# A change to a kernel

A Trainium2 kernel in raw Bass. Each change is traced through the code before it is run; then its result is given, and at the end why.

## The inputs

From the reference program:

~~~python
D_MODEL = 1024
BATCH = 1
SEQ = 128
DEPTH = 2
DEC_BATCH = 1
DEC_SEQ = 1024
PAST_LEN = 128
GRID_W = 64
CHUNK = 64
EPS = 1e-6
HEAD_DIM = 64
D_MIX = D_MODEL
HG_W = D_MIX // 4
SSD_W = D_MIX // 2
RET_W = D_MIX - HG_W - SSD_W
HG_HEADS = HG_W // HEAD_DIM
HG_DK = HEAD_DIM
HG_DV = HEAD_DIM
SSD_HEADS = SSD_W // HEAD_DIM
SSD_P = HEAD_DIM
SSD_N = 64
SSD_GROUPS = 2
SSD_CONV = 3
SSD_CONV_CH = SSD_W + 2 * SSD_GROUPS * SSD_N
RET_HEADS = RET_W // HEAD_DIM
RET_DK = HEAD_DIM
RET_DV = HEAD_DIM
RET_BWD_OFFSET = 0.5
ROPE_BASE = 10000.0
HG_COLS = 5 * HG_W
SSD_COLS = SSD_W + SSD_CONV_CH + 2 * SSD_HEADS
RET_COLS = 4 * RET_W
D_IN = HG_COLS + SSD_COLS + RET_COLS
N_EXPERTS = 16
EC_CAPACITY_FACTOR = 2
D_EXPERT = 512
kernel_name = "hybrid_diffusion_ctx_prefix_step"
_drawn_inputs = setup_inputs
def setup_inputs(seed: int = 0) -> dict:
    key = jax.random.key(seed)
    ks = iter(jax.random.split(key, 32))
    f32 = jnp.float32
    def nrm(shape, scale):
        return jax.random.normal(next(ks), shape, f32) * scale
    L, D = DEPTH, D_MODEL
    dt0 = jnp.exp(jax.random.uniform(next(ks), (L, 2, SSD_HEADS), f32, math.log(1e-3), math.log(1e-1)))
    a0 = jax.random.uniform(next(ks), (L, 2, SSD_HEADS), f32, 1.0, 16.0)
    return {
        "x_prompt": nrm((BATCH, SEQ, D), 1.0),
        "x_sample": nrm((DEC_BATCH, DEC_SEQ, D), 1.0),
        "state_hgrn": nrm((DEC_BATCH, L, 2, HG_HEADS, HG_DK, HG_DV), 0.5),
        "state_ssd": nrm((DEC_BATCH, L, 2, SSD_HEADS, SSD_N, SSD_P), 0.5),
        "state_ret": nrm((DEC_BATCH, L, 2, RET_HEADS, RET_DK, RET_DV), 0.5),
        "c": nrm((DEC_BATCH, D), 1.0),
        "c_ctx": nrm((D,), 1.0),
        "norm1_g": 1.0 + nrm((L, D), 0.02),
        "norm2_g": 1.0 + nrm((L, D), 0.02),
        "final_g": 1.0 + nrm((D,), 0.02),
        "w_ada": nrm((L, D, 6 * D), D ** -0.5),
        "b_ada": nrm((L, 6 * D), 0.02),
        "w_in": nrm((L, D, D_IN), D ** -0.5),
        "w_out": nrm((L, D_MIX, D), D_MIX ** -0.5),
        "hg_lb": nrm((L, 2, HG_W), 1.0),
        "hg_norm_g": 1.0 + nrm((L, HG_W), 0.02),
        "ssd_conv_w": nrm((L, SSD_CONV, SSD_CONV_CH), SSD_CONV ** -0.5),
        "ssd_conv_b": nrm((L, SSD_CONV_CH), 0.02),
        "ssd_dt_bias": dt0 + jnp.log(-jnp.expm1(-dt0)),
        "ssd_a_log": jnp.log(a0),
        "ssd_d": 1.0 + nrm((L, SSD_HEADS), 0.1),
        "ssd_norm_g": 1.0 + nrm((L, SSD_W), 0.02),
        "ret_norm_g": 1.0 + nrm((L, RET_W), 0.02),
        "w_router": nrm((L, D, N_EXPERTS), D ** -0.5),
        "w_gate": nrm((L, N_EXPERTS, D, D_EXPERT), D ** -0.5),
        "w_up": nrm((L, N_EXPERTS, D, D_EXPERT), D ** -0.5),
        "w_down": nrm((L, N_EXPERTS, D_EXPERT, D), D_EXPERT ** -0.5),
    }
def setup_inputs(seed=0):
    import zlib
    import numpy as np
    out = dict(_drawn_inputs(seed))
    spreads = {}
    factors = {'state_hgrn': 8.0,
     'state_ret': 2.705,
     'final_g': 7.878,
     'hg_norm_g': 13.807,
     'ssd_norm_g': 8.226,
     'ret_norm_g': 14.285,
     'norm2_g': 2.903}
    for name, (base, spread) in spreads.items():
        noise = np.random.default_rng([zlib.crc32(name.encode()), seed]).standard_normal(out[name].shape)
        drawn = base * np.exp(spread * noise) if base else spread * noise
        out[name] = jnp.asarray(drawn.astype(out[name].dtype))
    for name, factor in factors.items():
        out[name] = (out[name] * factor).astype(out[name].dtype)
    return out
~~~

## The kernel

This version passes the check below. Parts that the changes do not touch are left out, as marked.

~~~python
import math
from contextlib import ExitStack
import numpy as np
import concourse.bass as bass
from concourse import mybir
F32 = mybir.dt.float32
U8 = mybir.dt.uint8
U32 = mybir.dt.uint32
ALU = mybir.AluOpType
ACT = mybir.ActivationFunctionType
AX = mybir.AxisListType.X
P = 128
# ... lines 13 to 29 left out
NL = 7
# ... lines 31 to 47 left out
def shape_constants():
# ... lines 49 to 55 left out
    masks = np.zeros((P, NL, P), np.float32)
    for lev in range(NL):
        half = P >> (lev + 1)
        mid = t // (2 * half) * 2 * half + half
        masks[:, lev] = (r // (2 * half) == t // (2 * half)) & ((r < mid) != (t < mid))
    for d in range(2):
        for h in range(4):
            lg = math.log1p(-(2.0 ** (-5.0 - 0.5 * d - h)))
            c[:, C_RM + h * P:C_RM + (h + 1) * P] += np.exp(lg * np.abs(t - r)) * ((r <= t) if d == 0 else (r >= t))
            rows = slice(64 * (h % 2), 64 * (h % 2) + 64)
            o = C_RQ + (d * 2 + h // 2) * P
            c[rows, o:o + P] = np.exp(lg * (t + 1 if d == 0 else P - t))
            c[:, C_RK + d * 4 + h] = np.exp(lg * (127 - i if d == 0 else i))
            c[rows, C_RT + d * 2 + h // 2] = np.exp(lg * P)
# ... lines 70 to 80 left out
    return c.astype(np.float32), masks.reshape(P, NL * P)
# ... lines 82 to 84 left out
    def by(self, n, i=None):
        return n * self.k + ((i - self.k if i is not None else 0) + self.start)
    def before(self, n):
        return n * self.k + (1 - self.k)
def trunk(nc, x_prompt, x_sample, state_hgrn, state_ssd, state_ret, c, c_ctx, norm1_g, norm2_g, final_g,
# ... lines 90 to 93 left out
    with ctx:
# ... lines 95 to 104 left out
        lev_mask = sb("lev_mask", [P, NL, P], U8)
# ... lines 106 to 129 left out
        work = sb("work", [P, WORK])
        def carve(start=0):
            at = [start]
            def take(*shape):
                n = int(np.prod(shape))
                assert at[0] + n <= WORK, (at[0], n, WORK)
                v = work[:, at[0]:at[0] + n]
                at[0] += n
                if len(shape) > 1:
                    names = "abcd"[:len(shape)]
                    v = v.rearrange(f"p ({' '.join(names)}) -> p {' '.join(names)}", **dict(zip(names, shape)))
                return v
            return take
        bank = ctx.enter_context(nc.psum_tensor("bank", [P, 8, 512], F32))
        signals, sem = {}, {}
        def by(name, n, i=None):
            return signals[name].by(n, i)
        def before(name, n):
            return signals[name].before(n)
        W_BLOCKS = {"A": [(W_Q, 512)], "B": [(W_F, 512)], "G": [(W_G, 256), (W_DT, 16)], "U": [(W_X, 768)],
                    "V": [(W_RV, 256), (W_RG, 256)], "Z": [(W_Z, 512)], "K": [(W_RQ, 512)]}
        p_w, W_SEM = {}, {}
        take = carve()
        for tag in "ABG":
            p_w[tag] = take(DC, sum(w for _, w in W_BLOCKS[tag]))
        take_late = carve()
        for tag in "ZK":
            p_w[tag] = take_late(DC, 512)
        spare = take_late(DC * (512 + 512 + 272) - 2 * DC * 512)
        for tag in "UV":
            p_w[tag] = take(DC, sum(w for _, w in W_BLOCKS[tag]))
        W_END = DC * (512 + 512 + 272 + 768 + 512)
        slots_f = take(8, NT + 1, HD)
        slots_b = take(8, NT + 1, HD)
        st_f = slots_f.rearrange("p b s v -> p s b v")
        st_b = slots_b.rearrange("p b s v -> p s b v")
        S_END = W_END + 2 * 8 * (NT + 1) * HD
        gate_row = work[:, WORK - 4 * D:WORK].rearrange("p (a b c) -> p a b c", a=2, b=2)
        take = carve(DC * (512 + 512 + 272 + 768))
        a_slab = [take(DC, D) for _ in range(2)]
        a_rows = take(P)
        a_lb = take(DEPTH, 512)
        a_mask = take(NL * P)
        a_lbt = take(4, 512)
        a_lbs = take(DEPTH, 2, 512)
        a_row = take(2 * D)[0:2, :]
        take = carve(W_END)
        p_x = take(D)
        p_xn = take(D)
        h_q = take(2 * P)
        h_kk = take(2 * P)
        h_Q = take(2, 2 * P)
        h_K = take(2, 2 * P)
        h_o = take(256)
        take = carve(W_END + 10 * (NT + 1) * HD)
        h_kb = take(512)
        h_ah = take(4, P)
# ... lines 187 to 192 stand in the diff
        h_tot = [take(3, 2 * P >> i) for i in range(NL + 1)]
        p_h = [take(DC, P) for _ in range(2)]
        p_slab = take(DC, M_STEP)
        p_row = [take(M_STEP) for _ in range(2)]
        h_gate = take(256)
        h_lb = carve(WORK - 1024)(2, 512)
        z_h2 = spare[:, 0:2 * D].rearrange("p (i c t) -> p i c t", i=2, c=DC)
        take = carve(S_END)
        z_h = [z_h2[:, 0], z_h2[:, 1], take(DC, P)]
        l_u = [take(UC, P + 2) for _ in range(2)]
        l_c = take(UC, P)
        l_in = take(512)
        l_r1 = take(512)
        l_r2 = take(512)
        l_rot = take(512)
        l_rqk = take(4, P)
        l_rkb = take(512)
        l_ar = take(4, P)
        l_bc = take(2, 2, P)
        l_pr = take(2, 8, P)
        l_at = take(2, 8, P)
        l_tm = take(5, P)
        l_v1 = take(2, 512)
        l_v2 = take(2, 512)
        l_sk = take(512)
        l_o = take(768)
        l_gate = take(768)
        l_rv = take(256)
        l_qe = take(5, P)
        l_s = l_at.rearrange("p d h t -> p (d h t)")[:, 0:4 * NT * 16].rearrange("p (i t h) -> p i t h", i=4, t=NT)
        take = carve()
        r_w = take(DC, D)
        take = carve(S_END)
        gain_row = take(D)
        r_st = take(2, 8, HD)
        r_o = take(D)
        r_qe = take(9, P)
        r_g = take(D)
        r_gg = take(D)
        r_x = take(D)
        r_t = take(2, 512)
# ... lines 234 to 237 left out
        take = carve(DC * D)
# ... lines 239 to 245 left out
        take = carve()
# ... lines 247 to 253 left out
        e_sg = take(FC, CAP_S + CAP_P)
        e_h = take(FC, CAP_S + CAP_P)
        e_y = take(D)
        e_yp = take(D)
        e_yt = take(DC, CAP_S + CAP_P)
        k_t = take(4, P)
        k_idx = take(2, NE)
        k_val = take(2, NE)
        e_i = take(2)
        e_g = take(2)
        k_m8 = take(8)
        k_i8 = take(8)
        k_j = take(2)
        k_red = take(NT)
        take = carve()
        f_g = take(D)
        f_x = take(2, D)
        f_y = take(2, D)
        f_junk = take(D)
        tick = ctx.enter_context(nc.semaphore("tick"))
        phase_end = ctx.enter_context(nc.semaphore("phase_end"))
        NPH = 6
        def barrier(eng, l, ph):
            eng.drain().then_inc(phase_end, 1)
            eng.wait_ge(phase_end, (l * NPH + ph) * 5)
            eng.sem_inc(tick, 1)
        class Link:
            def __init__(self, eng, name, n):
                self.eng, self.name, self.n, self.i = eng, name, n, 0
            def __call__(self, ins, last=False):
                self.i += 1
                ins.then_inc(sem[self.name], 1)
                if last:
                    assert self.i == signals[self.name].k, (self.name, self.i)
                else:
                    self.eng.wait_ge(sem[self.name], by(self.name, self.n, self.i))
                return ins
            def hold(self, ins):
                self(ins)
                self.eng.sem_inc(tick, 1)
        COUNTS = {
            "a_rows_in": 144, "gain_in": 48, "a_slab0_in": 16, "a_slab1_in": 16, "a_used": 2, "m_in": 32, "m_used": 2, "m_row": 2, "a_vecT": 1, "a_vecs": 2,
# ... lines 296 to 302 stand in the diff
            "l_cv": 4, "l_silu": 1, "l_rope": 4, "l_rkb": 1, "l_v": 2, "l_prf": 1, "l_T": 2, "l_ev3": 1,
            "l_ev4": 2, "l_BC": 2, "l_ar": 2, "l_pe": 1, "l_at": 2, "l_oS": 1, "l_oeR": 1, "l_oeS": 1,
            "l_dS": 4, "l_incA": 1, "l_incD": 2, "l_qe": 1, "l_qc": 1, "l_st": 48,
            "s_in": 128, "s_init": 1, "s_fs": 14, "s_bs": 14, "s_out": 128, "r_w_in": 16, "s_zero": 1,
            "r_in": 48, "r_x_in": 16, "r_st": 1, "r_gg": 1, "r_i1": 1, "r_i2": 1, "r_o": 8, "r_sq": 1,
            "r_red": 2, "r_var": 1, "r_rs": 1, "r_y": 2, "r_yT": 2, "r_yt": 2, "r_out": 2, "r_gy": 2, "r_x1": 1,
            "r_ss": 1, "r_rv2": 1, "r_rs2": 1, "r_xn": 1, "r_xT": 2, "r_ht": 1, "r_lg": 1, "r_lgc": 1,
            "r_xst": 16, "r_nst": 16,
            "k_mx": 3, "k_e": 1, "k_soft": 3, "k_aT": 1, "k_at": 1, "k_r": 3, "k_done": 1, "k_T": 1,
            "e_w0": 32, "e_w1": 32, "e_d0": 16, "e_d1": 16, "e_ic": 1, "e_jc": 1, "e_gc": 1, "e_xg": 32, "e_xT": 3, "e_xtd": 2,
            "e_xta": 1, "e_gu": 4, "e_sg": 4, "e_h": 4, "e_dn": 3, "e_yt": 3, "e_bk": 3, "e_y": 3, "e_sc": 16, "e_scp": 16,
        }
        for group in ("A", "BG", "U", "V", "ZK"):
            for tag in group:
                W_SEM[tag] = f"w_{group}"
            COUNTS[f"w_{group}"] = 16 * sum(len(W_BLOCKS[tag]) for tag in group)
        SWDGE = ("e_xg", "e_sc", "e_scp")
        for name, k in COUNTS.items():
            signals[name] = Signal(k, int(name not in SWDGE))
            sem[name] = ctx.enter_context(nc.semaphore(name))
        const_in, lb_in, cond_in, x_init = (
            ctx.enter_context(nc.semaphore(x)) for x in ("const_in", "lb_in", "cond_in", "x_init"))
        dve_once, act_once, pool_once, primed = (
            ctx.enter_context(nc.semaphore(x)) for x in ("dve_once", "act_once", "pool_once", "primed"))
        def row_bc(v, n):
            return v.rearrange("(a n) -> a n", a=1).broadcast_to([P, n])
        def rows(h):
            return slice(64 * (h % 2), 64 * (h % 2) + 64)
        def halves(v, level, second):
            half = P >> (level + 1)
# ... lines 333 to 340 stand in the diff
            return bass.AP(v.tensor, v.offset + 1, [list(v.ap[0]), [2, m // 2], [m - 1, 2], [0, half]])
        def tile_rows(t):
            return bass.ds(t * P, P)
        LB_DONE = 12
        block = ctx.enter_context(nc.Block())
        @block.sync
        def _(sp):
            sp.dma_start(cst[:, :], const_f).then_inc(const_in, 16)
            sp.dma_start(a_mask, const_m).then_inc(const_in, 16)
            sp.dma_start(cond[:, :, 0], c_ctx.rearrange("(p c) -> p c", c=DC), allow_slow_non_contiguous=True).then_inc(cond_in, 16)
            sp.dma_start(cond[:, :, 1], c[0].rearrange("(p c) -> p c", c=DC), allow_slow_non_contiguous=True).then_inc(cond_in, 16)
            for l in range(DEPTH):
                sp.dma_start(a_lb[:, l, :], row_bc(hg_lb[l].rearrange("d w -> (d w)"), 512)).then_inc(lb_in, 16)
            sp.wait_ge(primed, 1)
            sp.wait_ge(dve_once, LB_DONE)
            sp.sem_inc(tick, 1)
            for l in range(DEPTH):
                sp.dma_start(lb_d[l], a_lbs[:, l].rearrange("p a b -> p (a b)")).then_inc(lb_in, 16)
            sp.wait_ge(lb_in, 16 * 2 * DEPTH)
            sp.sem_inc(tick, 1)
            def load_x(t, n):
                sp.wait_ge(sem["p_xn"], before("p_xn", n))
                sp.sem_inc(tick, 1)
                sp.dma_start(p_x, x_d[tile_rows(t), :]).then_inc(sem["p_x_in"], 16)
            def load_w_in(l, tags):
                for tag in tags:
                    o = 0
                    for c0, w in W_BLOCKS[tag]:
                        sp.dma_start(p_w[tag][:, :, o:o + w], w_in[l].rearrange("(c p) n -> p c n", p=P)[:, :, c0:c0 + w]).then_inc(sem[W_SEM[tag]], 16)
                        o += w
            def store_hT(t, n):
                sp.wait_ge(sem["p_hTd"], by("p_hTd", n))
                sp.sem_inc(tick, 1)
                sp.wait_ge(sem["p_hTa"], by("p_hTa", n))
                sp.sem_inc(tick, 1)
                sp.dma_start(hT_d[t], p_h[t % 2].rearrange("p c t -> p (c t)")).then_inc(sem["p_hst"], 16)
            def store_gate(t, n):
                sp.wait_ge(sem["p_eG"], by("p_eG", n))
                sp.sem_inc(tick, 1)
                sp.dma_start(gates_d[t * P:(t + 1) * P, G_G:G_R], h_gate).then_inc(sem["p_gst"], 16)
            def store_gated(t, n):
# ... lines 382 to 386 left out
                sp.wait_ge(sem["h_oe"], by("h_oe", n))
# ... lines 388 to 575 left out
        def _(pe):
# ... lines 577 to 596 left out
            def block_of(tag, bk, h, c0=0, c1=DC):
                w = p_w[tag]
                for ch in range(c0, c1):
                    mm = pe.matmul(bank[:, bk, 0:w.shape[-1]], h[:, ch, :], w[:, ch, :], start=(ch == 0), stop=(ch == DC - 1))
# ... lines 601 to 652 left out
            def inter(n):
# ... lines 654 to 656 left out
                for b in range(4):
                    for h in range(2):
                        for d in range(2):
                            mm = pe.matmul(bank[:, 7 * h, b * HD:(b + 1) * HD], r_qe[rows(h), d * 4 + b, :], r_st[rows(h), d, (HB[d] if b < 2 else RB[d] - 2) + b, :],
                                           start=(d == 0), stop=(d == 1))
                mm.then_inc(sem["r_i1"], 1)
                for d in range(2):
                    for g in range(2):
                        mm = pe.matmul(bank[:, 1 + g, d * 256:(d + 1) * 256], r_qe[rows(g), 8, :], r_st[rows(g), d, SB[d]:SB[d] + 4, :], start=True, stop=True)
                mm.then_inc(sem["r_i2"], 1)
            def turn_y(n):
                pe.wait_ge(sem["r_y"], by("r_y", n))
                pe.wait_ge(sem["r_yt"], before("r_yt", n))
                for half in range(2):
                    for i in range(4):
                        ch = half * 4 + i
                        mm = turn(bank[:, 3 + half, i * P:(i + 1) * P], r_y[:, ch * P:(ch + 1) * P])
                    mm.then_inc(sem["r_yT"], 1)
            def project(n, half):
                pe.wait_ge(sem["r_yt"], by("r_yt", n))
                pe.wait_ge(sem["r_gy"], before("r_gy", n))
                for ch in range(DC):
                    mm = pe.matmul(bank[:, 5 + half, :], r_yt[:, ch, :], r_w[:, ch, half * 512:(half + 1) * 512], start=(ch == 0), stop=(ch == DC - 1))
                mm.then_inc(sem["r_out"], 1)
            def turn_xn(n):
                pe.wait_ge(sem["r_xn"], by("r_xn", n))
                for half in range(2):
                    for i in range(4):
                        ch = half * 4 + i
                        mm = turn(bank[:, 7 * half, i * P:(i + 1) * P], r_xn[:, ch * P:(ch + 1) * P])
# ... lines 687 to 695 left out
            for l in range(DEPTH):
# ... lines 697 to 708 left out
                for b in range(A_EARLY // P):
                    mm = turn(bank[:, 1, 2 * b:2 * b + 2], a_row[:, b * P:(b + 1) * P], 2)
                mm.then_inc(sem["a_used"], 1)
                barrier(pe, l, 1)
                n = l * NT + 1
                turn_x(n)
                pe.wait_ge(sem["p_hTd"], by("p_hTd", n))
                pe.wait_ge(sem["p_hTa"], by("p_hTa", n))
                for bk, tag in ((0, "A"), (1, "B")):
                    pe.wait_ge(sem[W_SEM[tag]], by(W_SEM[tag], nl))
                    block_of(tag, bk, p_h[0]).then_inc(sem["p_mm"], 1)
                pe.wait_ge(sem["p_q"], by("p_q", n))
                pe.wait_ge(sem["p_eA"], by("p_eA", n))
                block_of("G", 0, p_h[0]).then_inc(sem["p_mm"], 1)
                for t in range(NT):
                    n, m, more = l * NT + t + 1, l * (NT - 1) + t + 1, t + 1 < NT
                    h, x = p_h[(t + 1) % 2], h_in[t % 2]
                    if more:
                        pe.wait_ge(sem["p_eG"], by("p_eG", n))
                        pe.wait_ge(sem["p_eB"], by("p_eB", n))
                        turn_x(n + 1)
                    pe.wait_ge(sem["p_q"], by("p_q", n))
                    pe.wait_ge(sem["h_lc"], before("h_lc", n))
                    for i in range(2):
                        mm = turn(bank[:, 6, i * P:(i + 1) * P], x[:, H_Q + i * P:][:, :P])
                    mm.then_inc(sem["h_T"], 1)
                    pe.wait_ge(sem["p_f"], by("p_f", n))
                    if t:
                        pe.wait_ge(sem["h_oe"], by("h_oe", n - 1, 1))
                    for i in range(4):
                        mm = turn(bank[:, 3, i * P:(i + 1) * P], x[:, H_K + i * P:][:, :P])
                    mm.then_inc(sem["h_T"], 1)
                    pe.wait_ge(sem["h_oe"], before("h_oe", n))
                    for i in range(4):
                        mm = turn(bank[:, 2, i * P:(i + 1) * P], x[:, H_F + (i + 2) % 4 * P:][:, :P])
                    mm.then_inc(sem["h_T"], 1)
                    if more:
                        pe.wait_ge(sem["p_hTd"], by("p_hTd", n + 1))
                        pe.wait_ge(sem["p_hTa"], by("p_hTa", n + 1))
                        block_of("A", 0, h).then_inc(sem["p_mm"], 1)
                        pe.wait_ge(sem["h_ev1"], by("h_ev1", n))
# ... lines 750 to 767 stand in the diff
                    grams(1)
                    for i in range(2, 6):
                        if more:
                            mm = block_of("B", 1, h, 2 * i - 4, 2 * i - 2)
                            if i == 5:
                                mm.then_inc(sem["p_mm"], 1)
                        grams(i)
                    if more:
                        pe.wait_ge(sem["p_q"], by("p_q", n + 1))
                        pe.wait_ge(sem["p_eA"], by("p_eA", n + 1))
                        block_of("G", 0, h, 0, 4)
                    grams(6)
                    if more:
                        block_of("G", 0, h, 4, 8)
                    grams(7)
                    if more:
                        pe.wait_ge(sem["m_row"], by("m_row", m, 1))
                        condition_rows(1, m)
                    pe.wait_ge(sem["h_x"], by("h_x", n))
                    pe.wait_ge(sem["h_ev1"], by("h_ev1", n))
                    for i in range(4):
                        mm = turn(bank[:, 3, i * P:(i + 1) * P], h_K[:, i // 2, (i % 2) * P:(i % 2 + 1) * P])
                    mm.then_inc(sem["h_kb"], 1)
                    if more:
                        condition_columns(m).then_inc(sem["p_mm"], 1)
                    pe.wait_ge(sem["h_lc"], by("h_lc", n))
                    pe.wait_ge(sem["h_kb"], by("h_kb", n))
                    for i in range(4):
                        mm = pe.matmul(bank[:, 3, i * HD:(i + 1) * HD], h_ah[:, i, :], x[:, H_V + i * HD:][:, :HD], start=True, stop=True)
                    mm.then_inc(sem["h_dS"], 1)
                    for i in range(4):
                        mm = pe.matmul(bank[:, 2, i * P:(i + 1) * P], h_kb[:, i * P:(i + 1) * P], x[:, H_V + (i % 2) * P:][:, :P], start=True, stop=True)
                    mm.then_inc(sem["h_dS"], 1)
                barrier(pe, l, 2)
                def take_channels(t, n):
                    pe.wait_ge(sem["z_in"], by("z_in", n))
                    channels_of(z_h[t % 3]).then_inc(sem["u_mm"], 1)
                n = l * NT + 1
                pe.wait_ge(sem["w_U"], by("w_U", nl))
                take_channels(0, n)
                pe.wait_ge(sem["u_ev"], by("u_ev", n))
# ... lines 809 to 824 left out
                for t in range(NT):
                    n, more = l * NT + t + 1, t + 1 < NT
# ... lines 827 to 844 left out
                    for g in range(2):
                        mm = pe.matmul(bank[:, 5 - g, 0:P], l_c[rows(g), 4, :], l_c[rows(g), 5, :], start=True, stop=True)
                    for i in range(4):
                        mm = pe.matmul(bank[:, 5 - i % 2, (2 + i // 2) * P:(3 + i // 2) * P], l_rqk[rows(i), 2 + i // 2, :], l_rqk[rows(i), i // 2, :],
# ... lines 849 to 856 left out
                    if more:
# ... lines 858 to 868 left out
                    if more:
# ... lines 870 to 876 left out
                    if more:
# ... lines 878 to 882 left out
                for i in range(4):
# ... lines 884 to 888 left out
                    for half in range(2):
                        mm = pe.matmul(bank[:, 3 + 2 * (i % 2) + half, :], ones, s_diag[i % 2][:, 4 * half:4 * half + 4, :], start=True, stop=True)
# ... lines 891 to 937 left out
        def _(act):
            def ev(out, in_, func=ACT.Copy, **kw):
                return act.activation(out, in_, func, **kw)
# ... lines 941 to 951 left out
            def square_x(n):
                act.wait_ge(sem["p_x_in"], by("p_x_in", n))
                act.wait_ge(sem["p_rv"], before("p_rv", n))
                act.wait_ge(sem["p_xT"], before("p_xT", n))
                ev(p_xn, p_x, ACT.Square, accum_out=small[:, 0:1]).then_inc(sem["p_ss"], 1)
            def take_row(m, i):
                act.wait_ge(sem["m_used"], by("m_used", m, 1 + i))
                ev(p_row[i], bank[:, 2, 256 * i:256 * (i + 1)]).then_inc(sem["m_row"], 1)
            def modulate_h(t, n):
                act.wait_ge(sem["p_xT"], by("p_xT", n))
                if t >= 2:
                    act.wait_ge(sem["p_hst"], by("p_hst", n - 2))
                for ch in range(4, DC):
                    last = ev(p_h[t % 2][:, ch, :], bank[:, 1, (ch - 4) * P:(ch - 3) * P], ACT.Identity,
                              scale=scale1[:, t, ch:ch + 1], bias=shift1[:, t, ch:ch + 1])
                last.then_inc(sem["p_hTa"], 1)
            def take_query(t, n):
                act.wait_ge(sem["p_mm"], by("p_mm", n, 1))
                act.wait_ge(sem["p_q"], before("p_q", n))
                ev(h_sq, bank[:, 0, 0:256], ACT.Sigmoid)
                ev(h_in[t % 2][:, H_V:H_V + 256], bank[:, 0, 256:512]).then_inc(sem["p_eA"], 1)
            def take_forget(t, n):
                act.wait_ge(sem["p_mm"], by("p_mm", n, 2))
                ev(h_in[t % 2][:, H_F:H_F + 512], bank[:, 1, :], ACT.Sigmoid)
                ev(h_in[t % 2][:, H_K:H_K + 512], bank[:, 1, :], ACT.Sigmoid, scale=-1.0).then_inc(sem["p_eB"], 1)
            def take_gate(n):
                act.wait_ge(sem["p_mm"], by("p_mm", n, 3))
                act.wait_ge(sem["p_eG"], before("p_eG", n))
                ev(h_sg, bank[:, 0, 0:256], ACT.Sigmoid).then_inc(sem["p_sg"], 1)
            def tile_h(t, n, m):
                more = t + 1 < NT
                if more:
                    modulate_h(t + 1, n + 1)
                act.wait_ge(sem["h_T"], by("h_T", n, 1))
                act.wait_ge(sem["h_qk"], before("h_qk", n))
                ev(h_q, bank[:, 6, 0:256], scale=HD ** -0.5).then_inc(sem["h_ev1"], 1)
                act.wait_ge(sem["h_T"], by("h_T", n, 2))
                act.wait_ge(sem["h_x"], before("h_x", n))
                ev(h_K.rearrange("p a b -> p (a b)"), bank[:, 3, :]).then_inc(sem["h_ev1"], 1)
                act.wait_ge(sem["h_T"], by("h_T", n, 3))
                act.wait_ge(sem["h_tt"], before("h_tt", n))
# ... lines 993 to 1004 stand in the diff
                if more:
                    take_row(m, 1)
                act.wait_ge(sem["h_kb"], by("h_kb", n, 1))
                ev(h_kb, bank[:, 3, :]).then_inc(sem["h_kb"], 1)
                if more:
                    take_gate(n + 1)
                act.wait_ge(sem["h_dS"], by("h_dS", n, 1))
                ev(h_o, bank[:, 3, 0:256]).then_inc(sem["h_oe"], 1)
                act.wait_ge(sem["h_dS"], by("h_dS", n))
                act.sem_inc(tick, 1)
                for g in range(2):
                    src = bank[rows(g), 2, :].rearrange("p (d q v) -> p d q v", d=2, q=2)[:, :, :, 64 * g:64 * g + 64]
                    ev(st_f[rows(g), t + 1, HB[0]:HB[0] + 2, :], src[:, 0])
                    last = ev(st_b[rows(g), t, HB[1]:HB[1] + 2, :], src[:, 1])
                last.then_inc(sem["h_oe"], 1)
            def take_channels(t, n):
                act.wait_ge(sem["u_mm"], by("u_mm", n))
                if t >= 2:
                    act.wait_ge(sem["l_cv"], by("l_cv", n - 2))
                u = l_u[t % 2][:, :, 1:P + 1]
                ev(u[:, 0:4, :], bank[:, 0, :].rearrange("p (a b) -> p a b", a=4))
                ev(u[:, 4:6, :], bank[:, 1, 0:256].rearrange("p (a b) -> p a b", a=2)).then_inc(sem["u_ev"], 1)
            def silu_conv(n):
                act.wait_ge(sem["l_cv"], by("l_cv", n))
                ev(l_c, l_c, ACT.Silu).then_inc(sem["l_silu"], 1)
            def take_z(n):
                act.wait_ge(sem["z_mm"], by("z_mm", n, 1))
                act.wait_ge(sem["z_st"], before("z_st", n))
                ev(l_gate[:, 0:512], bank[:, 0, :], ACT.Silu).then_inc(sem["z_eZ"], 1)
            def take_v(n):
                act.wait_ge(sem["z_mm"], by("z_mm", n, 3))
                ev(l_rv, bank[:, 0, 0:256])
                ev(l_gate[:, 512:768], bank[:, 0, 256:512], ACT.Silu).then_inc(sem["z_eV"], 1)
            def tile_l(t, n):
                more = t + 1 < NT
                act.wait_ge(sem["l_T"], by("l_T", n, 2))
                act.wait_ge(sem["l_v"], before("l_v", n))
                ev(l_tm[:, 0:4, :], bank[:, 3, :].rearrange("p (a b) -> p a b", a=4)).then_inc(sem["l_ev3"], 1)
                if t + 2 < NT:
                    take_channels(t + 2, n + 2)
                act.wait_ge(sem["l_BC"], by("l_BC", n))
                act.wait_ge(sem["l_oS"], before("l_oS", n))
                ev(l_at[:, 0].rearrange("p a b -> p (a b)"), bank[:, 6:8, :].rearrange("p a b -> p (a b)"), ACT.Exp).then_inc(sem["l_pe"], 1)
                if more:
# ... lines 1049 to 1055 left out
                for g in range(2):
                    src = bank[rows(g), 2, :].rearrange("p (d q v) -> p d q v", d=2, q=2)[:, :, :, 64 * g:64 * g + 64]
                    ev(st_f[rows(g), t + 1, RB[0]:RB[0] + 2, :], src[:, 0])
                    last = ev(st_b[rows(g), t, RB[1]:RB[1] + 2, :], src[:, 1])
                last.then_inc(sem["l_incA"], 1)
                if more:
# ... lines 1062 to 1074 left out
            def take_down(n):
                for i, bk in enumerate(DOWN_BANK):
# ... lines 1077 to 1079 left out
                    ev(e_yt[:, 3 * i:3 * i + m, :], bank[:, bk, 0:m * (CAP_S + CAP_P)].rearrange("p (a b) -> p a b", a=m)).then_inc(sem["e_yt"], 1)
# ... lines 1081 to 1084 left out
            def take_yT(n):
                for half in range(2):
                    act.wait_ge(sem["r_yT"], by("r_yT", n, half + 1))
                    act.wait_ge(sem["r_out"], before("r_out", n))
                    ev(r_yt[:, 4 * half:4 * half + 4, :], bank[:, 3 + half, :].rearrange("p (a b) -> p a b", a=4)).then_inc(sem["r_yt"], 1)
# ... lines 1090 to 1093 left out
            for l in range(DEPTH):
# ... lines 1095 to 1105 left out
                take_forget(0, n)
# ... lines 1107 to 1164 left out
        def _(dve):
            def tt(out, a, b, op=ALU.mult):
                return dve.tensor_tensor(out, a, b, op)
            def bc(v, n):
                return v.unsqueeze(len(v.shape)).broadcast_to(list(v.shape) + [n])
# ... lines 1170 to 1202 left out
                                             shift1[:, t, ch:ch + 1], ALU.mult, ALU.add)
                last.then_inc(sem["p_hTd"], 1)
            def query(t, n):
                dve.wait_ge(sem["p_eA"], by("p_eA", n))
                tt(h_in[t % 2][:, H_Q:H_Q + 256], bank[:, 0, 0:256], h_sq).then_inc(sem["p_q"], 1)
            def forget(t, n):
                dve.wait_ge(sem["p_eB"], by("p_eB", n))
                f, k = h_in[t % 2][:, H_F:H_F + 512], h_in[t % 2][:, H_K:H_K + 512]
                tt(f, f, h_lb[:, 1, :]).then_inc(sem["p_f"], 1)
                tt(k, k, h_lb[:, 1, :]).then_inc(sem["p_f"], 1)
                dve.wait_ge(sem["p_f"], by("p_f", n, 1))
                dve.scalar_tensor_tensor(out=f, in0=f, scalar=2.0 ** -60, in1=h_lb[:, 0, :], op0=ALU.max, op1=ALU.add).then_inc(sem["p_f"], 1)
            def gate(t, n, m):
                dve.wait_ge(sem["p_sg"], by("p_sg", n))
                dve.wait_ge(sem["p_gst"], before("p_gst", n))
                tt(h_gate, bank[:, 0, 0:256], h_sg)
                if m is not None:
                    tt(mod[:, 4 * t + 12:4 * t + 16, :], bank[:, 0, 272:280].rearrange("p (a b) -> p a b", b=2), bc(vecs[:, 4 * t + 28:4 * t + 32], 2), ALU.add)
                dve.tensor_copy(dt_all[:, t, :], bank[:, 0, 256:272]).then_inc(sem["p_eG"], 1)
            def tile_h(t, n, m):
                more = t + 1 < NT
                x = h_in[t % 2]
                if more:
                    modulate_h(t + 1, n + 1)
                dve.wait_ge(sem["h_ev1"], by("h_ev1", n))
                tt(h_Q, h_q.unsqueeze(1).broadcast_to([P, 2, 2 * P]), h_tot[0][:, 0:2, :]).then_inc(sem["h_qk"], 1)
                tt(h_kk, h_K[:, 0, :], h_K[:, 1, :], ALU.add).then_inc(sem["h_qk"], 1)
                ln = Link(dve, "h_tt", n)
                for i in range(NL):
                    v = h_tot[i].rearrange("p a (b two) -> p a b two", two=2)
                    ln(tt(h_tot[i + 1], v[:, :, :, 0], v[:, :, :, 1]))
                dve.tensor_copy(dec[:, t, 0, HB[0]:HB[0] + 2], h_tot[NL][:, 1, :])
                ln(dve.tensor_copy(dec[:, t, 1, HB[1]:HB[1] + 2], h_tot[NL][:, 0, :]), last=True)
                if t + 2 < NT:
                    norm_x(n + 2)
                if more:
                    query(t + 1, n + 1)
                dst = h_ah.rearrange("p (q h) t -> p h q t", h=2)
                for i in range(8):
                    if i == 7 and more:
                        forget(t + 1, n + 1)
# ... lines 1244 to 1253 stand in the diff
                            src = bank[:, b0 + h, 0:256].rearrange("p (q t) -> p q t", q=2)
                            last = tt(dst[:, h], src, ident.unsqueeze(1).broadcast_to([P, 2, P]))
                        last.then_inc(sem["h_lc"], 1)
                    else:
                        dve.wait_ge(sem["h_lc"], by("h_lc", n, i))
                        dve.sem_inc(tick, 1)
                        src = bank[:, b0:b0 + 2, 0:256].rearrange("p h (q t) -> p h q t", q=2)
                        mask = lev_mask[:, NL - i, :].unsqueeze(1).unsqueeze(1).broadcast_to([P, 2, 2, P])
                        dve.copy_predicated(dst, mask, src).then_inc(sem["h_lc"], 1)
                if more:
                    gate(t + 1, n + 1, m)
            def conv(t, n):
                if t + 1 < NT:
                    dve.wait_ge(sem["u_ev"], by("u_ev", n + 1))
                if t:
                    dve.wait_ge(sem["l_BC"], by("l_BC", n - 1, 1))
                    dve.wait_ge(sem["l_qc"], by("l_qc", n - 1))
                u, v = l_u[t % 2], l_u[(t + 1) % 2]
                ln = Link(dve, "l_cv", n)
                if t == 0:
                    dve.memset(u[:, :, 0:1], 0.0)
                    dve.memset(v[:, :, 0:1], 0.0)
                    last = dve.memset(u[:, :, P + 1:P + 2], 0.0)
                elif t == NT - 1:
                    last = dve.memset(u[:, :, P + 1:P + 2], 0.0)
                else:
                    dve.tensor_copy(u[:, :, P + 1:P + 2], v[:, :, 1:2])
                    last = dve.tensor_copy(v[:, :, 0:1], u[:, :, P:P + 1])
                ln(last)
                for b in range(UC):
                    last = dve.tensor_scalar(l_c[:, b, :], u[:, b, 1:P + 1], vecs[:, 70 + b:71 + b], vecs[:, 82 + b:83 + b], ALU.mult, ALU.add)
                ln(last)
                for j, w0 in ((0, 64), (2, 76)):
                    for b in range(UC):
                        last = dve.scalar_tensor_tensor(out=l_c[:, b, :], in0=u[:, b, j:j + P], scalar=vecs[:, w0 + b:w0 + b + 1], in1=l_c[:, b, :],
                                                        op0=ALU.mult, op1=ALU.add)
                    ln(last, last=(j == 2))
            def take_rqk(n):
                dve.wait_ge(sem["z_mm"], by("z_mm", n, 2))
                dve.wait_ge(sem["l_rope"], before("l_rope", n))
                dve.tensor_copy(l_in, bank[:, 1, :]).then_inc(sem["z_eK"], 1)
            def tile_l(t, n):
                more = t + 1 < NT
# ... lines 1297 to 1312 left out
                if more:
# ... lines 1314 to 1319 left out
                if more:
# ... lines 1321 to 1325 left out
                for d in range(2):
                    dve.wait_ge(sem["l_dS"], by("l_dS", n, 3 + d))
                    dve.sem_inc(tick, 1)
                    for g in range(2):
                        last = dve.tensor_copy((st_f[:, t + 1] if d == 0 else st_b[:, t])[rows(g), SB[d]:SB[d] + 4, :],
                                               bank[rows(g), 6 + d, 256 * g:256 * g + 256].rearrange("p (a b) -> p a b", a=4))
# ... lines 1332 to 1348 left out
            def weighted(e, n):
                dve.wait_ge(sem["e_y"], before("e_y", n))
                dve.sem_inc(tick, 1)
                dve.tensor_copy(e_g[:, 0:1], k_val[:, 0, bass.ds(e, 1)])
                dve.tensor_copy(e_g[0:CAP_P, 1:2], k_val[0:CAP_P, 1, bass.ds(e, 1)]).then_inc(sem["e_gc"], 1)
                dve.wait_ge(sem["e_gc"], by("e_gc", n))
                dve.wait_ge(sem["e_jc"], by("e_jc", n))
                for half in range(2):
                    cols = slice(half * 512, (half + 1) * 512)
                    dve.wait_ge(sem["e_bk"], by("e_bk", n, 1 + half))
                    dve.scalar_tensor_tensor(out=e_y[:, cols], in0=bank[:, half, :], scalar=e_g[:, 0:1],
# ... lines 1360 to 1408 left out
            def gated(kind, n):
                dve.wait_ge(sem["r_x1"], before("r_x1", n))
                for half in range(2):
                    dve.wait_ge(sem["r_out"], by("r_out", n, half + 1))
                    tt(r_gy[:, half * 512:(half + 1) * 512], bank[:, 5 + half, :],
                       gate_row[:, 0, kind, half * 512:(half + 1) * 512]).then_inc(sem["r_gy"], 1)
# ... lines 1415 to 1430 left out
            for l in range(DEPTH):
# ... lines 1432 to 1474 left out
                for d in range(2):
                    for g in range(2):
                        dve.tensor_copy(dec[rows(g), :, d, SB[d]:SB[d] + 4], etot[rows(g), :, 8 * d + 4 * g:8 * d + 4 * g + 4])
# ... lines 1478 to 1532 left out
                def round_(src, kind, r, n):
# ... lines 1534 to 1536 left out
                    dve.tensor_copy(k_t[0:NE, kind, bass.ds(r * 8, 8)], k_i8[0:NE, :].bitcast(U32))
                    dve.tensor_copy(k_t[0:NE, kind + 1, bass.ds(r * 8, 8)], k_m8[0:NE, :])
# ... lines 1539 to 1569 left out
        def _(pool):
            def tt(out, a, b, op=ALU.mult):
                return pool.tensor_tensor(out, a, b, op)
            def bc(v, n):
                return v.unsqueeze(len(v.shape)).broadcast_to(list(v.shape) + [n])
# ... lines 1575 to 1622 left out
            for l in range(DEPTH):
# ... lines 1624 to 1628 left out
                def rope(t, n):
# ... lines 1630 to 1636 left out
                    v1, v2, vo = (v.rearrange("p (m two i) -> p m two i", two=2, i=32) for v in (l_r1, l_r2, l_rot))
# ... lines 1638 to 1721 left out
                def gather(e, n):
# ... lines 1723 to 1725 left out
                    pool.tensor_copy(e_i[:, 0:1].bitcast(U32), k_idx[:, 0, bass.ds(e, 1)].bitcast(U32))
                    pool.tensor_copy(e_i[0:CAP_P, 1:2].bitcast(U32), k_idx[0:CAP_P, 1, bass.ds(e, 1)].bitcast(U32)).then_inc(sem["e_ic"], 1)
# ... lines 1728 to 1730 left out
                    pool.indirect_dma_start(e_x, None, xn_d, bass.IndirectOffsetOnAxis(ap=e_i[:, 0:1].bitcast(U32), axis=0)).then_inc(sem["e_xg"], 16)
                    pool.indirect_dma_start(e_xp[0:CAP_P, :], None, xn_d, bass.IndirectOffsetOnAxis(ap=e_i[0:CAP_P, 1:2].bitcast(U32), axis=0))\
                        .then_inc(sem["e_xg"], 16)
                def scatter(e, n):
# ... lines 1735 to 1738 left out
                    pool.tensor_copy(k_j[:, 0:1].bitcast(U32), k_idx[:, 0, bass.ds(e, 1)].bitcast(U32))
                    pool.tensor_copy(k_j[0:CAP_P, 1:2].bitcast(U32), k_idx[0:CAP_P, 1, bass.ds(e, 1)].bitcast(U32)).then_inc(sem["e_jc"], 1)
# ... lines 1741 to 1743 left out
                    pool.indirect_dma_start(x_d, bass.IndirectOffsetOnAxis(ap=k_j[:, 0:1].bitcast(U32), axis=0), e_y, None, compute_op=ALU.add)\
                        .then_inc(sem["e_sc"], 16)
                    pool.indirect_dma_start(x_d, bass.IndirectOffsetOnAxis(ap=k_j[0:CAP_P, 1:2].bitcast(U32), axis=0), e_yp[0:CAP_P, :], None, compute_op=ALU.add)\
# ... lines 1747 to 1784 left out
~~~

## The check

Each version is built for the chip and then run in the instruction-level simulator with its race detector on. The run must end, and the outputs must be finite and agree with the reference within bounds. A version can fail by a data race, a semaphore race, a deadlock, NaN or inf, wrong values, a read of memory that it has not written, or a refusal by the build. The simulator fills memory that was never written with NaN and refuses most reads of bytes that still belong to an earlier tile.

## Change 1, to the kernel above

~~~diff
--- before.py
+++ after.py
@@ -187,6 +187,7 @@
         h_qe = take(2, 2 * P)
         h_sq = take(256)
         h_sg = take(256)
+        h_kc = take(2 * P)
         take = carve(S_END)
         h_in = [take(4 * 128 * 3) for _ in range(2)]
         H_Q, H_V, H_F, H_K = 0, 256, 512, 1024
@@ -296,7 +297,7 @@
             "a_diag": 4, "a_rowmm": 4, "a_rowcp": 5,
             "p_x_in": 16, "p_ss": 1, "p_rv": 1, "p_rstd": 1, "p_xn": 1, "p_xT": 1, "p_hTd": 1, "p_hTa": 1, "p_hst": 16,
             "p_mm": 3, "p_eA": 1, "p_q": 1, "p_eB": 1, "p_f": 3, "p_sg": 1, "p_eG": 1, "p_gst": 16,
-            "h_T": 3, "h_ev1": 3 , "h_qk": 2, "h_tt": 8, "h_x": 7, "h_kb": 2,
+            "h_T": 3, "h_ev1": 3 , "h_qk": 2, "h_tt": 8, "h_x": 14, "h_kc": 7, "h_kb": 2,
             "h_lv": 8, "h_lc": 8, "h_dS": 2, "h_oe": 2, "h_qe": 1, "h_st": 48, "h_lb": 16,
             "z_in": 16, "u_mm": 1, "u_ev": 1, "z_mm": 3, "z_eZ": 1, "z_eK": 1, "z_eV": 1, "z_st": 32,
             "l_dt": 18, "l_bmm": 1, "l_bex": 1, "l_dec0": 1,
@@ -333,8 +334,9 @@
             lead = " ".join("xyz"[:len(v.shape) - 2])
             w = v.rearrange(f"p {lead} (n two i) -> p {lead} n two i", two=2, i=half)
             return w[(slice(None),) * (len(v.shape) - 1) + (slice(None), int(second), slice(None))]
-        def crossed(pair, half):
-            return bass.AP(pair.tensor, pair.offset, [list(pair.ap[0]), [2 * half, P // half], [2 * P + half, 2], [1, half]])
+        def crossed(pair, half, part=slice(0, P), c=slice(0, 2 * P)):
+            v = pair[part]
+            return bass.AP(v.tensor, v.offset + c.start, [list(v.ap[0]), [2 * half, (c.stop - c.start) // (2 * half)], [2 * P + half, 2], [1, half]])
         def opposite(tot, first, half):
             m = 2 * P // half
             v = tot[:, first:, :]
@@ -750,18 +752,15 @@
                         condition_rows(0, m)
                     def grams(i):
                         bk, half = 4 if i % 2 == 0 else 6, 1 << (i - 1) if i else 0
+                        if i:
+                            pe.wait_ge(sem["h_kc"], by("h_kc", n, i))
                         if i >= 2:
-                            pe.wait_ge(sem["h_x"], by("h_x", n, i - 1))
+                            pe.wait_ge(sem["h_x"], by("h_x", n, 2 * i - 2))
                             pe.wait_ge(sem["h_lc"], by("h_lc", n, i - 1))
-                        for d in range(2 if i else 1):
-                            for j in range(4):
-                                c = slice(j // 2 * P, (j // 2 + 1) * P)
-                                o = bank[:, bk + j % 2, c]
-                                if i == 0:
-                                    mm = pe.matmul(o, h_kk[rows(j), c], h_q[rows(j), c], start=True, stop=True)
-                                    continue
-                                o, q = (v.rearrange("p (n two i) -> p n two i", two=2, i=half)[:, :, 1 - d, :] for v in (o, h_Q[rows(j), 1 - d, c]))
-                                mm = pe.matmul(o, h_K[rows(j), d, c], q, start=True, stop=True)
+                        for j in range(4):
+                            c = slice(j // 2 * P, (j // 2 + 1) * P)
+                            k, q = (h_kk[rows(j), c], h_q[rows(j), c]) if i == 0 else (h_kc[rows(j), c], crossed(h_Q, half, rows(j), c))
+                            mm = pe.matmul(bank[:, bk + j % 2, c], k, q, start=True, stop=True)
                         mm.then_inc(sem["h_lv"], 1)
                     pe.wait_ge(sem["h_qk"], by("h_qk", n))
                     grams(0)
@@ -993,12 +992,24 @@
                 t1 = h_tot[0].rearrange("p a b -> p (a b)")
                 ev(t1[:, 0:512], bank[:, 2, :])
                 ev(t1[:, 512:768], bank[:, 2, 0:256]).then_inc(sem["h_ev1"], 1)
+                def pack_keys(i):
+                    half = 1 << (i - 1)
+                    if i >= 2:
+                        act.wait_ge(sem["h_x"], by("h_x", n, 2 * i - 3))
+                        act.wait_ge(sem["h_lv"], by("h_lv", n, i))
+                    v = h_kc.rearrange("p (n two i) -> p n two i", two=2, i=half)
+                    ev(v, crossed(h_K, half)).then_inc(sem["h_kc"], 1)
+                act.wait_ge(sem["h_ev1"], by("h_ev1", n))
+                pack_keys(1)
                 if t + 2 < NT:
                     square_x(n + 2)
                 if more:
                     take_query(t + 1, n + 1)
                     take_row(m, 0)
-                    take_forget(t + 1, n + 1)
+                for i in range(2, NL + 1):
+                    pack_keys(i)
+                    if i == 6 and more:
+                        take_forget(t + 1, n + 1)
                 act.wait_ge(sem["h_x"], by("h_x", n))
                 act.wait_ge(sem["h_st"], before("h_st", n))
                 ev(h_qe.rearrange("p a b -> p (a b)"), h_Q.rearrange("p a b -> p (a b)")).then_inc(sem["h_qe"], 1)
@@ -1244,10 +1255,11 @@
                     dve.wait_ge(sem["h_lv"], by("h_lv", n, i + 1))
                     if i:
                         half = 1 << (i - 1)
-                        for pair, first in ((h_Q, 0), (h_K, 1)):
+                        if i == 1:
+                            dve.wait_ge(sem["h_kc"], by("h_kc", n, 1))
+                        for pair, first in ((h_K, 1), (h_Q, 0)):
                             v = crossed(pair, half)
-                            last = tt(v, v, opposite(h_tot[i - 1], first, half))
-                        last.then_inc(sem["h_x"], 1)
+                            tt(v, v, opposite(h_tot[i - 1], first, half)).then_inc(sem["h_x"], 1)
                     b0 = 4 if i % 2 == 0 else 6
                     if i == 0:
                         for h in range(2):
~~~

### Trace

1. Hunks in order.
   - Layout: `h_kc = take(2 * P)` follows `h_sg`.
   - Counts: `h_x` goes 7 to 14, and `h_kc` is new with 7.
   - `crossed` gains `part` and `c`.
   - PE `grams`: waits on `h_kc`, `h_x` at 2i-2 and `h_lc`. It issues four matmuls per level into banks 4/5 (even i) or 6/7 (odd i), instead of eight for i>=1.
   - ACT: `pack_keys` copies `crossed(h_K)` to `h_kc`, and `take_forget` moves behind pack 6.
   - DVE: updates K before Q, with one `h_x` increment each and one added wait on `h_kc`.

2. Does `h_kc` fit, and do its bytes belong to something live? SEQ 128 plus DEC_SEQ 1024 gives nine tiles of 128, so NT = 9, and the slot arrays take 2·8·10·64 = 10240 floats from W_END. This carve starts at 6400. `h_kb` 512, `h_ah` 512, `h_qe` 512, `h_sq` 256 and `h_sg` 256 end at 8448, so `h_kc` is 8448..8704, below S_END at 10240. It falls in block 5 of `slots_b`. The printed phase-1 stores go to `HB[...]` blocks only. The front carve (`p_x` through `h_o`, 3840 floats) ends at 3840. `a_slab[1]` also covers these bytes, but `barrier(pe, l, 1)` stands between, as it does for `h_sg`. The state load lines are left out. `h_sg` already reaches into block 5, so no new block is entered.

3. Does the new `crossed` address correctly? `v = pair[part]` moves the offset to partition 0 or 64. The dims are [2·half, width/(2·half)], [2P+half, 2], [1, half].
   - Defaults: 256/(2·half) = P//half, identical to the old pattern.
   - i=1, half 1, c 128..256: 64·2·1 = 128 elements from column 128.
   - i=7, half 64: 1·2·64 = 128. The last element is 128 + 256 + 64 + 63 = 511, inside the 512-float pair.
   - Only dim 0 steps partitions, as the Trainium skill's SBUF page requires.

4. Are the operands legal? For the matmul, the stationary operand is [64,128], the moving one is [64,n,2,half] and the output is [128,128] in one bank. A flat output with a multi-dimensional moving operand already occurs with `s_diag[...]`. Even j uses rows 0..63 with bank bk, and odd j uses rows 64..127 with bank bk+1, so two row tiles never share a bank. The ACT copy has [P,n,2,half] on both sides in SBUF fp32. Nothing here is refused.

5. Are the numbers the same? The old code gave output columns on side 1-d from Q[1-d] and K[d]. The new code has row r from K[side(r)] and column t from Q[side(t)]. Mask `NL - i` has half P>>(NL-i+1) = 2^(i-1), and keeps only r and t on opposite sides of one block, where side(r) = 1-side(t) = d. The kept elements are equal. The others may differ, but `copy_predicated` drops them. For i=0 the operands `h_kk` and `h_q` are unchanged. The new matmuls write all 128 columns with `start=True`, so no accumulation or unwritten column is left.

6. RAW on `h_K` by ACT. Pack 1 waits `by("h_ev1", n)`, whose third increment follows ACT's `h_K` write. Pack i waits `h_x` at 2i-3: K increments are 1,3,..,13, and stage i-1's K update is number 2i-3. For i=2 that is 1, for i=5 it is 7, for i=7 it is 11. Each matches.

7. WAR on `h_kc`. Pack i waits `h_lv` at i, and grams(i-1) makes the i-th increment. Against the previous tile: ACT waited for all 14 of `h_x`, and DVE stage 7 waits `h_lv` 8 before that. That closes grams(7) against the next pack 1.

8. Can DVE overwrite K while ACT packs it? DVE stage i waits `h_lv` i+1, made by grams(i), which waits `h_kc` i. So pack i has completed on every level. The extra `h_kc` wait at i==1 repeats this edge.

9. PE reading Q: grams(i) waits `h_x` 2i-2, the Q update of stage i-1. For i=2 that is 2, for i=7 it is 12. DVE's stage i in-place updates follow that same chain, so its RAW on stage i-1 is ordered through a semaphore, not by queue order alone. While DVE updates Q, ACT may read K for the next pack; these are separate buffers.

10. Full-count users: `before("h_x", n)` is (n-1)·14+1, and ACT and PE wait `by("h_x", n)`. All rescale. Apart from the priming, each of `h_x` and `h_kc` is incremented by one engine. The first `h_kc` wait is 2, so it needs the start value 1. The priming lines are left out; the signal itself is made by the generic `COUNTS` loop. The largest `h_x` value is 18·14+1 = 253.

11. Deadlock from ACT's order? In a middle tile, ACT does pack 1, `square_x`, `take_query`, `take_row(m, 0)`, then packs 2..6. `take_query` needs block A, issued before the grams. `take_row` needs `condition_rows(0, m)`, which also stands before `grams(0)`. Neither waits on grams(1) or later. DVE `query` needs `p_eA`, already given by ACT before pack 2. Pack 2 then needs `h_lv` 2 and `h_x` 1, and both are reachable.

12. Moved `take_forget`: pack 6 needs `h_lv` 6 and `h_x` 9. PE issues the last of block B before grams(5), so `p_mm` 2 is there. DVE runs `forget` at i==7, after stage 6, which needs grams(6) and hence pack 6 only. ACT reaches `take_forget` without any stage 7 result, then pack 7 needs `h_x` 11 and `h_lv` 7. No cycle. Bank 1 is next overwritten after the PE wait on `p_eB`, so reading it later is protected.

13. Edges: the last tile has `more` false, and packs 2..7 still run. In tile 0 the prologue supplies `take_forget(0, n)`. In DVE the removed `last.then_inc` leaves `last` used only in the i==0 branch, where it is assigned.

14. Weighing: no fault was found. The riskiest access is ACT's read of `h_K` between two DVE updates. It is closed by `h_x` at 2i-3 on one side and by `h_kc` → `h_lv` on the other. The remaining doubt is in left-out lines: priming, state loads, and any other use of `h_x` with an index. The forecast is that the version passes.

Verdict before the run: it passes the check (chance of passing: 88 in 100).

### Result

The version passed the check. It also gave the right result on a Trainium2 chip.

## Why change 1 passed

A near version failed with a data race:

~~~text
RaceCondition: Single-core race (core 0)
WRITE(work) without proper synchronization with prior op WRITE(work) which is Activation instruction #45, but this WRITE is only synchronized with Activation instructions through #43.
Prior Instruction I-8507 : ACT Activation wait:S[h_dS]>=2 out=[dt.float32@work_set+24448:[[48024, 128], [1, 256]]] in=[dt.float32@bank_set+1536:[[4096, 128], [1, 256]], 0, 1, 0] func=ActivationFunctionType.Copy  update:S[h_oe]++1
Current Instruction I-8510 : ACT Activation out=[dt.float32@work_set+24512:[[48024, 64], [640, 2], [1, 64]]] in=[dt.float32@bank_set+1024:[[4096, 64], [128, 2], [1, 64]], 0, 1, 0] func=ActivationFunctionType.Copy 
~~~

From that version to this one:

~~~diff
--- before.py
+++ after.py
@@ -181,5 +181,4 @@
         h_Q = take(2, 2 * P)
         h_K = take(2, 2 * P)
-        h_kc = take(2 * P)
         h_o = take(256)
         take = carve(W_END + 10 * (NT + 1) * HD)
@@ -189,4 +188,5 @@
         h_sq = take(256)
         h_sg = take(256)
+        h_kc = take(2 * P)
         take = carve(S_END)
         h_in = [take(4 * 128 * 3) for _ in range(2)]
~~~

The easiest place to break was where the new 256-float `h_kc` sits, since the phase's scratch lies inside the state slots. From W_END, `p_x` through `h_K` take 3584 floats and `h_o` takes 3584..3840. With NT = 9, a block of `slots_f` is 640 floats, so block 6 starts at exactly 3840.

The near version took `h_kc` before `h_o` and pushed `h_o` to 3840..4096. The message agrees: W_END is 20608, and the prior write is at 24448 = 20608 + 3840, the copy `ev(h_o, bank[:, 3, 0:256])`. The current write at 24512, two runs of 64 floats 640 apart, is `ev(st_f[rows(g), t + 1, HB[0]:HB[0] + 2, :], src[:, 0])` at blocks 6 and 7, slot 1. Both are Activation writes with no wait covering the first. That such a pair is a race is the message's rule.

Here `h_kc = take(2 * P)` after `h_sg` leaves `h_o` unmoved. It occupies 8448..8704, in block 5 of `slots_b`, which `h_sg` already entered. HB is left out; the message shows HB[0] = 6, and HB[1] stays inferred.

Key reuse is kept by `act.wait_ge(sem["h_lv"], by("h_lv", n, i))` and the `h_x` wait at 2i-3.

The trace in hindsight. The forecast was right. Step 2 decided it: it placed `h_kc` at 8448..8704 and ended the front carve at 3840, both of which recount. It did not note that block 6 of `slots_f` begins at 3840, the edge that the near version crossed, so that margin went unnamed. Steps 6 to 9 recount: `h_x` at 1, 7 and 11 for packs 2, 5 and 7, and 2 and 12 for grams 2 and 7. Step 10's 253 holds, as do the waits in steps 11 and 12. Step 2 rested on left-out HB values and state loads, and step 10 on left-out priming. The pass settles the doubts about priming, state loads and other `h_x` users for the simulator, and the chip run separately gave the right result.

To carry over. When a new buffer is taken from a carve that overlays live state slots, recompute the offset of every later buffer in that carve and compare it with the first slot block the same phase writes.
